# A change to a kernel

A Trainium2 kernel in Tile. Each change is traced through the code before it is run; then its result is given, and at the end why.

## The inputs

From the reference program:

~~~python
D_MODEL = 1024
BATCH = 1
SEQ = 1024
DEPTH = 1
GRID_W = 64
CTX_LEN = 256
EPS = 1e-6
F_GROUPS = 4
F_GROUP_DIM = 128
F_WIDTH = F_GROUPS * F_GROUP_DIM
DN_HEADS = 4
DN_DK = 128
DN_DV = 128
DN_WIDTH = DN_HEADS * DN_DV
DN_CONV = 3
DN_CHUNK = 64
MLA_HEADS = 8
MLA_Q_LORA = 384
MLA_KV_LORA = 256
MLA_NOPE = 64
MLA_ROPE = 32
MLA_V = 64
MLA_WIDTH = MLA_HEADS * MLA_V
ROPE_BASE = 10000.0
Q_BLOCK = 128
N_BRANCH = 3
BRANCH_WIDTH = 512
IN_WIDTHS = (F_WIDTH, F_WIDTH,
             DN_HEADS * DN_DK, DN_HEADS * DN_DK, DN_WIDTH, DN_WIDTH, 4 * DN_HEADS,
             MLA_Q_LORA, MLA_KV_LORA, MLA_ROPE, MLA_WIDTH,
             N_BRANCH * D_MODEL)
D_IN = 2 * F_WIDTH + 2 * DN_HEADS * DN_DK + 2 * DN_WIDTH + 4 * DN_HEADS + MLA_Q_LORA + MLA_KV_LORA + MLA_ROPE + MLA_WIDTH + N_BRANCH * D_MODEL
kernel_name = 'hybrid_fourier_deltanet_mla_diffusion_trunk'
_drawn_inputs = setup_inputs
def setup_inputs(seed: int = 0) -> dict:
    key = jax.random.key(seed)
    ks = jax.random.split(key, 24)
    f32 = jnp.float32
    def nrm(k, shape, fan_in):
        return jax.random.normal(k, shape, f32) * (fan_in ** -0.5)
    def gain(k, shape):
        return 1.0 + 0.02 * jax.random.normal(k, shape, f32)
    dt = jnp.exp(jax.random.uniform(ks[10], (DEPTH, 2, DN_HEADS), f32, math.log(1e-3), math.log(1e-1)))
    dn_dt_bias = dt + jnp.log(-jnp.expm1(-dt))
    dn_a_log = jnp.log(jax.random.uniform(ks[11], (DEPTH, 2, DN_HEADS), f32, 1.0, 16.0))
    return {
        'x': jax.random.normal(ks[0], (BATCH, SEQ, D_MODEL), f32),
        'c': jax.random.normal(ks[1], (BATCH, D_MODEL), f32),
        'ctx': jax.random.normal(ks[2], (BATCH, CTX_LEN, D_MODEL), f32),
        'c_ctx': jax.random.normal(ks[3], (D_MODEL,), f32),
        'w_mod': nrm(ks[4], (DEPTH, D_MODEL, 3 * D_MODEL), D_MODEL),
        'b_mod': 0.02 * jax.random.normal(ks[5], (DEPTH, 3 * D_MODEL), f32),
        'g_pre': gain(ks[6], (DEPTH, D_MODEL)),
        'g_post': gain(ks[7], (DEPTH, D_MODEL)),
        'w_in': nrm(ks[8], (DEPTH, D_MODEL, D_IN), D_MODEL),
        'f_w': nrm(ks[9], (DEPTH, F_GROUPS, F_GROUP_DIM, F_GROUP_DIM), F_GROUP_DIM),
        'dn_conv': nrm(ks[12], (DEPTH, DN_CONV, 2 * DN_HEADS * DN_DK + DN_WIDTH), DN_CONV),
        'dn_a_log': dn_a_log,
        'dn_dt_bias': dn_dt_bias,
        'dn_norm': gain(ks[13], (DEPTH, DN_DV)),
        'mla_q_norm': gain(ks[14], (DEPTH, MLA_Q_LORA)),
        'mla_w_uq': nrm(ks[15], (DEPTH, MLA_Q_LORA, MLA_HEADS * (MLA_NOPE + MLA_ROPE)), MLA_Q_LORA),
        'mla_kv_norm': gain(ks[16], (DEPTH, MLA_KV_LORA)),
        'mla_w_ukv': nrm(ks[17], (DEPTH, MLA_KV_LORA, MLA_HEADS * (MLA_NOPE + MLA_V)), MLA_KV_LORA),
        'w_branch': nrm(ks[18], (DEPTH, N_BRANCH, BRANCH_WIDTH, D_MODEL), BRANCH_WIDTH),
        'w_out': nrm(ks[19], (DEPTH, D_MODEL, D_MODEL), D_MODEL),
    }
def setup_inputs(seed=0):
    import zlib
    import numpy as np
    out = dict(_drawn_inputs(seed))
    spreads = {}
    factors = {'g_pre': 3.803, 'g_post': 5.822, 'dn_norm': 7.34, 'mla_q_norm': 8.0, 'mla_kv_norm': 8.0}
    for name, (base, spread) in spreads.items():
        noise = np.random.default_rng([zlib.crc32(name.encode()), seed]).standard_normal(out[name].shape)
        drawn = base * np.exp(spread * noise) if base else spread * noise
        out[name] = jnp.asarray(drawn.astype(out[name].dtype))
    for name, factor in factors.items():
        out[name] = (out[name] * factor).astype(out[name].dtype)
    return out
~~~

## The kernel

This version passes the check below. Parts that the changes do not touch are left out, as marked.

~~~python
from contextlib import ExitStack
import numpy as np
import concourse.bass as bass
import concourse.tile as tile
from concourse import mybir
FP32 = mybir.dt.float32
F32R = mybir.dt.float32r
AF = mybir.ActivationFunctionType
ALU = mybir.AluOpType
AX = mybir.AxisListType
PSUM = bass.MemoryType.PSUM
DRAM = bass.MemoryType.DRAM
P = 128
# ... lines 14 to 17 left out
EPS = 1e-6
H = 4
HM = 8
KR = 96
DVE_PL = ()
LAST_PL = (5, 7, 9)
# ... lines 24 to 31 stand in the diff
SH = 7
PFB, PHB = 8, 5
M_FX, M_FZ, M_Q, M_K, M_V, M_Z, M_CQ, M_CKV, M_MZ, M_G = 0, 4, 8, 12, 16, 20, 24, 27, 29, 33
M_SMALL = 57
NT_IN = 58
GROUP0 = (M_SMALL, M_K, M_K + 1, M_K + 2, M_K + 3, M_V, M_V + 1, M_V + 2, M_V + 3)
# ... lines 38 to 47 left out
MK_ID, MK_LE, MK_GE, MK_LT, MK_GT, MK_OFF, MK_DIAG = 0, 1, 2, 3, 4, 5, 8
NMK = 10
# ... lines 50 to 56 left out
def rope_const():
    rows = L // 64
    row = np.repeat(np.arange(rows, dtype=np.float32), 64)
    col = np.tile(np.arange(64, dtype=np.float32), rows)
    inv = (np.float32(10000.0) ** (-np.arange(8, dtype=np.float32) / np.float32(8))).astype(np.float32)
    ar, ac = row[:, None] * inv, col[:, None] * inv
    ang = np.concatenate([ar, ar, ac, ac], -1).astype(np.float32)
    sign = np.concatenate([-np.ones(8), np.ones(8), -np.ones(8), np.ones(8)]).astype(np.float32)
    cos = np.cos(ang).T.astype(np.float32)
    sin = (np.sin(ang) * sign).T.astype(np.float32)
# ... lines 67 to 81 left out
def cols(v, n):
    return np.ascontiguousarray(np.asarray(v).reshape(n, P).T)
PERM32 = np.concatenate([np.arange(8, 16), np.arange(0, 8), np.arange(24, 32), np.arange(16, 24)])
def prep(inp):
# ... lines 86 to 89 left out
    d["xT"] = np.ascontiguousarray(np.concatenate([x.T, f("ctx")[0].T], 1))
# ... lines 91 to 101 left out
    big = np.concatenate([w[:, o[0]:o[6]], w[:, o[7]:o[9]], w[:, o[10]:o[12]]], 1)
    kpe = w[:, o[9]:o[10]]
    small = np.concatenate([kpe, kpe[:, PERM32], w[:, o[6]:o[7]], np.zeros((1024, 48), w.dtype)], 1)
    d["win"] = np.concatenate([mtiles(big), mtiles(small)], 0)
# ... lines 106 to 116 left out
    d["mk"] = masks_const()
# ... lines 118 to 126 left out
    def tile(self, shape, dt, name, bufs=1):
        return self.of.get(name, self.rest).tile(shape, dt, name=name, bufs=bufs)
class K:
# ... lines 130 to 137 left out
    def bc(self, ap, shape):
        return ap.broadcast_to(shape)
    def split(self, raw, hi, lo):
        nc = self.nc
        if self.smode == "pool":
            nc.gpsimd.tensor_scalar(out=hi, in0=raw, scalar1=1.0, scalar2=None, op0=ALU.mult)
            nc.gpsimd.tensor_tensor(out=lo, in0=raw, in1=hi, op=ALU.subtract)
        else:
            nc.scalar.copy(out=hi, in_=raw)
            nc.gpsimd.tensor_tensor(out=lo, in0=raw, in1=hi, op=ALU.subtract)
# ... lines 148 to 162 left out
    def mm3(self, out, whi, wlo, rhi, rlo, ks, start=True, stop=True):
        nc = self.nc
        n = len(ks)
        for j, k in enumerate(ks):
# ... lines 167 to 169 left out
    def inproj_g(self, mt, ctx=False):
        hi, lo = self.wload(self.a["win"][mt], KT)
        if ctx:
            ps = self.psmm.tile([P, 512], FP32, name="mm", bufs=2)[:, 0:LC]
            self.mm3(ps, hi, lo, lambda k: self.hchi[:, k, :], lambda k: self.hclo[:, k, :], range(KT))
            yield ps
            return
        for c in range(2):
# ... lines 178 to 180 left out
            yield ps
    def inproj(self, mt, ctx=False):
        return list(self.inproj_g(mt, ctx))
    def build(self):
        with ExitStack() as es:
# ... lines 186 to 201 left out
            self.ybd = dr.tile([H, P, L], FP32, name="ybd")
            self.yad = dr.tile([H, P, L], FP32, name="yad")
# ... lines 204 to 206 left out
            self.zbd = dr.tile([H, P, L], FP32, name="zbd")
            self.tcd = dr.tile([8, P, L], FP32, name="tcd")
            self.mabd = dr.tile([8, P, L], FP32, name="mabd")
            self.kqd = dr.tile([H, 4, P, L], FP32, name="kqd")
# ... lines 211 to 213 left out
            self.keep = esk.enter_context(tc.tile_pool(name="keep", bufs=1))
            esc = ExitStack()
            hcp = esc.enter_context(tc.tile_pool(name="hcp", bufs=1, side="right"))
            self.hchi = hcp.tile([P, KT, LC], F32R, name="hchi")
            self.hclo = hcp.tile([P, KT, LC], F32R, name="hclo")
            esp = ExitStack()
            self.psmm = esp.enter_context(tc.tile_pool(name="psmm", bufs=2, space=PSUM))
# ... lines 221 to 227 stand in the diff
                    for h in range(H):
                        yield from self.lat_load(h)
                ld = loads()
                for i, _ in enumerate(self.gdn_ctx(pcs[1:5], pcs[5:9])):
                    for _ in range(FILLC[i % len(FILLC)] if i >= FC0 else 0):
                        next(ld, None)
                for _ in ld:
                    pass
            esc.close()
            with tc.tile_pool(name="fp", bufs=1, side="right", reuse_waits="tile") as self.fp:
                self.fourier()
            with ExitStack() as esg:
# ... lines 240 to 248 stand in the diff
            with tc.tile_pool(name="pre", bufs=1, side="right", reuse_waits="tile") as self.pre:
                self.merge_ab()
                esh.close()
                esq = ExitStack()
                self.kq = es.enter_context(tc.tile_pool(name="kq", bufs=1, reuse_waits="tile"))
# ... lines 254 to 259 left out
    def load_const(self):
# ... lines 261 to 265 left out
        self.mk = cp.tile([P, NMK, P], FP32, name="mk")
        nc.sync.dma_start(out=self.mk[:, 0], in_=a["mk"][:, 0])
# ... lines 268 to 283 left out
    def ipow(self, out, in_, e):
# ... lines 285 to 287 left out
        self.nc.gpsimd.tensor_tensor(out=out, in0=in_, in1=s.broadcast_to(n), op=ALU.pow)
    def prologue(self):
        nc, tc, a = self.nc, self.tc, self.a
        with ExitStack() as es:
            xp = es.enter_context(tc.tile_pool(name="xp", bufs=1, side="right"))
            xt = [xp.tile([P, LT], FP32, name=f"xt{k}") for k in range(KT)]
            sc = self.sc
            nc.scalar.activation(out=sc, in_=self.c2, func=AF.Tanh, scale=0.5)
            nc.vector.scalar_tensor_tensor(out=sc, in0=sc, scalar=1.0, in1=self.c2, op0=ALU.add, op1=ALU.mult)
            acc = xp.tile([P, LT], FP32, name="acc")
            def mod_part(s, b):
                row = self.mod_row(2 * s + b, 2, lambda: xp.tile([P, 1024], FP32, name="wm", bufs=4))
                rs = xp.tile([2, 512], FP32, name="mrow", bufs=1)
                nc.scalar.copy(out=rs, in_=row)
                ps = self.pp([P, 8]).rearrange("p (k j) -> p k j", j=2)
                for kk in range(4):
                    nc.tensor.transpose(out=ps[:, kk, :], in_=rs[:, kk * P:(kk + 1) * P],
                                        identity=self.mk[0:2, MK_ID, 0:2])
                ms = slice(8 * s + 4 * b, 8 * s + 4 * b + 4)
                nc.vector.scalar_tensor_tensor(out=self.mod[:, ms], in0=ps, scalar=0.5,
                                               in1=self.bmod[:, ms].unsqueeze(2).broadcast_to([P, 4, 2]),
                                               op0=ALU.mult, op1=ALU.add)
                if s == 1:
                    ks = slice(4 * b, 4 * b + 4)
                    nc.vector.scalar_tensor_tensor(out=self.gs[:, ks], in0=self.mod[:, ms], scalar=1.0,
                                                   in1=self.gpre[:, ks].unsqueeze(2).broadcast_to([P, 4, 2]),
# ... lines 314 to 336 left out
            for b, n in ((0, 4), (4, 4), (8, 2)):
                rp = self.g([P, n * P])
                for t in range(n):
                    dg = xp.tile([P, P], FP32, name="dg", bufs=4)
                    nc.vector.tensor_scalar(out=dg, in0=self.mk[:, MK_ID, :], scalar1=r10[:, b + t:b + t + 1], scalar2=None,
                                            op0=ALU.mult)
                    nc.tensor.matmul(rp[:, t * P:(t + 1) * P], self.ones, dg, start=True, stop=True)
                nc.scalar.copy(out=rb[:, b * P:(b + n) * P], in_=rp)
# ... lines 345 to 347 left out
            pl = [self.pp([P, 512]) for _ in range(2)]
# ... lines 349 to 352 left out
            for i in range(0, ng, 2):
                m = min(2, ng - i)
                nc.tensor.matmul(pc[i // 2][:, 0:m, :].rearrange("p a (b c) -> p (a b) c", c=P), zr,
                                 zr.unsqueeze(1).broadcast_to([P, 2 * m, P]), start=True, stop=False)
            for k in range(KT):
# ... lines 358 to 366 left out
                for j, sl, dhi, dlo in ((0, slice(0, L), self.hhi[:, k, :], self.hlo[:, k, :]),
# ... lines 368 to 370 left out
                    sh = self.mod[:, k, j:j + 1]
                    nc.scalar.activation(out=dhi, in_=hk[:, sl], func=AF.Identity, bias=sh)
                    nc.vector.scalar_tensor_tensor(out=dlo, in0=hk[:, sl], scalar=sh, in1=dhi,
                                                   op0=ALU.add, op1=ALU.subtract)
# ... lines 375 to 383 left out
            nc.sync.dma_start(out=self.mk[:, 1:], in_=a["mk"][:, 1:])
            nc.sync.dma_start(out=self.par, in_=a["par"])
            nc.sync.dma_start(out=self.rv, in_=a["rvec"][0:1, 0:16].broadcast_to([P, 16]))
# ... lines 387 to 411 left out
    def gates_ab(self, smc, sml):
        nc, gp, kp = self.nc, self.gp, self.keep
        sm = gp.tile([P, L], FP32, name="lk", bufs=2)
        smx = gp.tile([P, L], FP32, name="lk", bufs=2)
        nc.scalar.copy(out=smx[0:80, 0:LC], in_=smc[0:80])
        for c in range(2):
            nc.scalar.copy(out=sm[0:80, c * 512:(c + 1) * 512], in_=sml[c][0:80])
# ... lines 419 to 421 left out
        idn = self.mk[:, MK_ID, :]
# ... lines 423 to 426 left out
        nc.vector.tensor_tensor(out=x, in0=ab_ps[:, :, 0:8],
                                in1=self.rv[:, 8:16].unsqueeze(1).broadcast_to([P, 10, 8]), op=ALU.add)
        b = gp.tile([P, 10, 8], FP32, name="abb")
        nc.scalar.activation(out=b, in_=ab_ps[:, :, 8:16], func=AF.Exp, scale=-1.0)
        nc.vector.tensor_scalar(out=b, in0=b, scalar1=1.0, scalar2=None, op0=ALU.add)
        self.beta = kp.tile([P, 2, 10, H], FP32, name="beta")
# ... lines 433 to 436 left out
        nc.scalar.activation(out=ax, in_=ax, func=AF.Exp, scale=-1.0)
        nc.scalar.activation(out=ax, in_=ax, func=AF.Ln, bias=1.0)
        nc.vector.scalar_tensor_tensor(out=x, in0=x, scalar=0.0, in1=ax, op0=ALU.max, op1=ALU.add)
        ea = gp.tile([P, 8], FP32, name="ea")
        nc.scalar.activation(out=ea, in_=self.rv[:, 0:8], func=AF.Exp)
        nc.vector.tensor_scalar(out=ea, in0=ea, scalar1=-1.0, scalar2=None, op0=ALU.mult)
        self.gg = kp.tile([P, 2, 10, H], FP32, name="gg")
# ... lines 444 to 456 stand in the diff
            for d, g_ in enumerate((gf, gb)):
                nc.tensor.matmul(e_ps[:, row, d * 40:(d + 1) * 40], self.mk[:, mks[d], :], g_, start=True, stop=True)
        nc.tensor.matmul(e_ps[:, 2, :], self.ones, self.gg.rearrange("p d c h -> p (d c h)"), start=True, stop=True)
        self.ex = kp.tile([P, 3, 2, 10, H], FP32, name="ex")
        self.Sc = kp.tile([P, H, 2, P], FP32, name="Sc")
# ... lines 462 to 465 left out
    def t4(self, n=L):
        return self.gp.tile([P, L], FP32, name="t4", bufs=self.nb["t4"])[:, 0:n]
    def conv_part(self, p, cv, b, w):
        nc, m = self.nc, p.shape[1]
        nc.scalar.activation(out=cv[:, b:b + m], in_=p, func=AF.Copy, scale=w[:, 1:2])
# ... lines 471 to 474 left out
    def silu2(self, cv, out):
        th = self.t4()
        self.nc.scalar.activation(out=th, in_=cv, func=AF.Tanh, scale=0.5)
        self.nc.vector.scalar_tensor_tensor(out=out, in0=th, scalar=1.0, in1=cv, op0=ALU.add, op1=ALU.mult)
    def conv_silu(self, chunks, j, out):
        nc = self.nc
        cv = self.t4()
        w = self.conv[:, j, :]
        b = 512
        a = next(chunks)
# ... lines 485 to 487 left out
        yield
        p = next(chunks)
# ... lines 490 to 495 left out
    def k_rows(self, kT, al, tok, ktok, bk, beta, eD):
        nc, gp = self.nc, self.gp
        idn = self.mk[:, MK_ID, :]
        ssk = gp.tile([P, 8], FP32, name="ssk", bufs=2)
        for b in range(2):
# ... lines 501 to 503 left out
            nc.scalar.copy(out=ktok(b), in_=tp)
            sq = self.t4(512)
# ... lines 506 to 513 left out
        nc.vector.tensor_tensor(out=bk[:, 0], in0=beta, in1=rk2.unsqueeze(1).broadcast_to([P, 2, 8]), op=ALU.mult)
        nc.vector.tensor_scalar(out=bk[:, 1], in0=bk[:, 0], scalar1=-1.0, scalar2=None, op0=ALU.mult)
        nc.vector.tensor_tensor(out=bk[:, 2], in0=bk[:, 1], in1=eD, op=ALU.mult)
        return ivk
    def v_rows(self, vT, al, tok, vtok, ivk):
        nc = self.nc
        idn = self.mk[:, MK_ID, :]
        for b in range(2):
# ... lines 522 to 524 left out
            nc.vector.tensor_tensor(out=vtok(b), in0=tp, in1=ivk[:, 4 * b:4 * b + 4].unsqueeze(2).broadcast_to([P, 4, P]),
                                    op=ALU.mult)
    def lat_load(self, h):
        nc, gp = self.nc, self.gp
# ... lines 529 to 532 left out
        yield from self.conv_silu(self.inproj_g(M_K + h), 4 + h, kT)
# ... lines 534 to 537 left out
        yield
        vT = self.t4()
        yield from self.conv_silu(self.inproj_g(M_V + h), 8 + h, vT)
# ... lines 541 to 543 left out
        yield
        qT = gp.tile([P, L], FP32, name="lk", bufs=2)
        yield from self.conv_silu(self.inproj_g(M_Q + h), h, qT)
        nc.sync.dma_start(out=self.kqd[h, 1], in_=qT)
        sqq = self.t4()
# ... lines 549 to 553 left out
        yield
# ... lines 555 to 571 left out
        nc.vector.scalar_tensor_tensor(out=br, in0=ps, scalar=0.5, in1=br, op0=ALU.mult, op1=ALU.add)
        nc.sync.dma_start(out=self.gd[:, 512 * c:512 * c + 512], in_=br)
    def gdn_prep(self, kap, qap, gsl, bsl):
        nc, gp, mk = self.nc, self.gp, self.mk
        n = 4
# ... lines 577 to 610 stand in the diff
            if qap is not None:
                gq = self.pp(sh)
                for u in range(n):
                    nc.tensor.matmul(gq[:, u, :], kap(4 * hf + u), qap(4 * hf + u), start=True, stop=True)
                nc.vector.tensor_tensor(out=Qf[:, hs], in0=gq, in1=D, op=ALU.mult)
            yield
        Z16, R16 = yield from self.invert16(Y)
        yield
        Ms = []
        for hf in range(2):
            hs = slice(4 * hf, 4 * hf + 4)
            Ms.append((yield from self.invert(Y[:, hs], Z16[:, hs], R16[:, hs])))
            yield
        return [(Ms[u // 4][:, 0, u % 4, :], Ms[u // 4][:, 1, u % 4, :]) for u in range(8)], Qf
    def invert16(self, Y):
        nc, gp = self.nc, self.gp
        yd = self.dram.tile([8, 8, 16, 16], FP32, name="yd", bufs=2)
        for b in range(8):
            s = slice(16 * b, 16 * b + 16)
            nc.sync.dma_start(out=yd[b].rearrange("u r c -> r u c"), in_=Y[s, :, s])
        X = gp.tile([64, 16, 16], FP32, name="X16", bufs=1)
        nc.sync.dma_start(out=X, in_=yd.rearrange("b u r c -> (b u) r c"))
        XX = gp.tile([P, 16, 16], FP32, name="XX16", bufs=1)
        nc.vector.tensor_scalar(out=XX[0:64], in0=X, scalar1=-1.0, scalar2=None, op0=ALU.mult)
        nc.vector.tensor_scalar(out=XX[64:128].rearrange("p r c -> p c r"), in0=X, scalar1=-1.0, scalar2=None, op0=ALU.mult)
        N = gp.tile([P, 16, 16], FP32, name="N16", bufs=1)
        nc.vector.memset(N, 0.0)
        nc.vector.memset(N.rearrange("p a b -> p (a b)")[:, 0::17], 1.0)
        tmp = gp.tile([P, 16 * 16], FP32, name="tmp16", bufs=1)
        for i in range(14, -1, -1):
            m = 15 - i
            tv = tmp[:, 0:m * m].rearrange("p (j k) -> p j k", k=m)
            nc.vector.tensor_tensor(out=tv, in0=XX[:, i:i + 1, i + 1:16].broadcast_to([P, m, m]),
                                    in1=N[:, i + 1:16, i + 1:16].rearrange("p k j -> p j k"), op=ALU.mult)
            nc.vector.tensor_reduce(out=N[:, i, i + 1:16], in_=tv, axis=AX.X, op=ALU.add)
        yield
        O = gp.tile([P, 1024], FP32, name="big", bufs=1)[0:64].rearrange("p (r k c) -> p r k c", r=16, k=4)
        nc.vector.tensor_copy(out=O[:, :, 0, :], in_=N[0:64])
        nc.scalar.copy(out=O[:, :, 1, :], in_=N[64:128])
        nc.vector.tensor_copy(out=O[:, :, 2, :].rearrange("p r c -> p c r"), in_=N[64:128])
        nc.scalar.copy(out=O[:, :, 3, :].rearrange("p r c -> p c r"), in_=N[0:64])
        zd = self.dram.tile([8, 8, 16, 64], FP32, name="zd", bufs=2)
        nc.sync.dma_start(out=zd.rearrange("b u r c -> (b u) (r c)"), in_=O.rearrange("p r k c -> p (r k c)"))
        Z = gp.tile([P, 8, 4, 16], FP32, name="Z16", bufs=1)
        for b in range(8):
            nc.sync.dma_start(out=Z[16 * b:16 * b + 16].rearrange("r u k c -> r u (k c)"), in_=zd[b].rearrange("u r c -> r u c"))
        R = gp.tile([P, 8, 2, 16], FP32, name="R16", bufs=1)
        self.mix_r(Z, R, 0)
        return Z, R
    def mix_r(self, Z, R, i):
        nc = self.nc
        o, e = self.par[:, 4 * i:4 * i + 1], self.par[:, 4 * i + 1:4 * i + 2]
        Rf = R.rearrange("p a k s -> p a (k s)")
# ... lines 664 to 667 left out
    def invert(self, Y, Z, R):
        nc, gp, mk, par = self.nc, self.gp, self.mk, self.par
        n = 4
        sh = [P, n, P]
        for i, s in enumerate(LEVELS):
            o, e, no, ne = (par[:, 4 * i + j:4 * i + j + 1] for j in range(4))
            c = P // s
            off = mk[:, MK_OFF + i:MK_OFF + i + 1, :]
            Ym = gp.tile(sh, FP32, name="Ym", bufs=self.nb["Ym"])
            nc.gpsimd.tensor_tensor(out=Ym, in0=Y, in1=off.broadcast_to(sh), op=ALU.mult)
            V = self.pp([P, n, s])
            for u in range(n):
                nc.tensor.matmul(V[:, u, :], Ym[:, u, :], R[:, u, 1, :], start=True, stop=True)
            L2 = gp.tile(sh, FP32, name="L2", bufs=self.nb["Ym"])
            nc.vector.tensor_tensor(
                out=L2.rearrange("p a (c s) -> p a c s", s=s), in0=V.unsqueeze(2).broadcast_to([P, n, c, s]),
                in1=off.rearrange("p a (c s) -> p a c s", s=s).broadcast_to([P, n, c, s]), op=ALU.mult)
            last = s == 64
            AB = self.pp([P, n, 1 if last else 2, s])
            if not last:
                Vs = gp.tile([P, n * 32], FP32, name="Vs", bufs=1)[:, 0:n * s].rearrange("p (a s) -> p a s", s=s)
                nc.scalar.copy(out=Vs, in_=V)
                dg = mk[:, MK_DIAG + i:MK_DIAG + i + 1, :]
                L3 = gp.tile(sh, FP32, name="L3", bufs=1)
                nc.gpsimd.tensor_tensor(
                    out=L3.rearrange("p a (c s) -> p a c s", s=s), in0=R[:, :, 0:1, :].broadcast_to([P, n, c, s]),
                    in1=dg.rearrange("p a (c s) -> p a c s", s=s).broadcast_to([P, n, c, s]), op=ALU.mult)
            for u in range(n):
                nc.tensor.matmul(AB[:, u, 0, :], L2[:, u, :], R[:, u, 0, :], start=True, stop=True)
            if last:
                break
            for u in range(n):
                nc.tensor.matmul(AB[:, u, 1, :], L3[:, u, :], Vs[:, u, :], start=True, stop=True)
            Zn = gp.tile([P, 1024], FP32, name="big", bufs=1) if s == 32 else gp.tile([P, 512], FP32, name="Zn", bufs=1)
            Zn = Zn.rearrange("p (a k t s) -> p a k t s", a=n, k=4, t=2)
            T = gp.tile([P, 4 * n * 32], FP32, name="T", bufs=1)[:, 0:4 * n * s].rearrange(
                "p (e a k s) -> p e a k s", e=2, k=2, a=n)
            nc.scalar.activation(out=T[:, 0], in_=AB, func=AF.Copy, scale=no)
            nc.scalar.activation(out=T[:, 1], in_=AB, func=AF.Copy, scale=ne)
            zin = Z.rearrange("p a k s -> p (a k) s").unsqueeze(2)
            pm = par[:, 4 * i:4 * i + 2].rearrange("p (x t s) -> p x t s", x=1, s=1)
            nc.vector.tensor_tensor(out=Zn.rearrange("p a k t s -> p (a k) t s"), in0=zin.broadcast_to([P, 4 * n, 2, s]),
                                    in1=pm.broadcast_to([P, 4 * n, 2, s]), op=ALU.mult)
            nc.vector.tensor_tensor(out=Zn[:, :, 0:2, 1, :], in0=Zn[:, :, 0:2, 1, :], in1=T[:, 0], op=ALU.add)
            nc.vector.tensor_tensor(out=Zn[:, :, 2:4, 0, :], in0=Zn[:, :, 2:4, 0, :], in1=T[:, 1], op=ALU.add)
            Z = Zn.rearrange("p a k t s -> p a k (t s)")
            R = gp.tile([P, n, 2, 2 * s], FP32, name=f"Rn{s}", bufs=1)
            self.mix_r(Z, R, i + 1)
            yield
        M = gp.tile([P, 2, n, P], FP32, name="M", bufs=self.nb["M"])
        T = gp.tile([P, 4 * n * 32], FP32, name="T", bufs=1).rearrange("p (e a s) -> p e a s", e=2, a=n)
        nc.scalar.activation(out=T[:, 0], in_=AB[:, :, 0, :], func=AF.Copy, scale=no)
        nc.scalar.activation(out=T[:, 1], in_=AB[:, :, 0, :], func=AF.Copy, scale=ne)
        nc.vector.tensor_scalar(out=M[:, 0, :, 0:64], in0=Z[:, :, 0, :], scalar1=o, scalar2=None, op0=ALU.mult)
        nc.vector.scalar_tensor_tensor(out=M[:, 0, :, 64:128], in0=Z[:, :, 0, :], scalar=e, in1=T[:, 0],
                                       op0=ALU.mult, op1=ALU.add)
        nc.vector.scalar_tensor_tensor(out=M[:, 1, :, 0:64], in0=Z[:, :, 2, :], scalar=o, in1=T[:, 1],
                                       op0=ALU.mult, op1=ALU.add)
        nc.vector.tensor_scalar(out=M[:, 1, :, 64:128], in0=Z[:, :, 2, :], scalar1=e, scalar2=None, op0=ALU.mult)
        return M
    def gdn_step(self, st, c, S, kap, ktok, vtok, M, bkc, eg, eL, lat, last, al):
        nc, gp = self.nc, self.gp
        y = gp.tile([P, 2, P], FP32, name="y", bufs=2)
        if S is None:
            for dr in range(2):
                nc.vector.tensor_scalar(out=y[:, dr], in0=vtok(dr), scalar1=-1.0, scalar2=None, op0=ALU.mult)
        else:
            a = al([P, 2, P])
            for dr in range(2):
                nc.tensor.matmul(a[:, dr], kap(dr), S[:, dr], start=True, stop=True)
            for dr in range(2):
                nc.vector.scalar_tensor_tensor(out=y[:, dr], in0=a[:, dr], scalar=eg(dr), in1=vtok(dr),
                                               op0=ALU.mult, op1=ALU.subtract)
        w = al([P, 2, P])
        for dr in range(2):
            nc.tensor.matmul(w[:, dr], M(dr), y[:, dr], start=True, stop=True)
        if not last:
            u2 = gp.tile([P, 2, P], FP32, name="u2", bufs=2)
            for dr in range(2):
                nc.scalar.activation(out=u2[:, dr], in_=w[:, dr], func=AF.Copy, scale=bkc(2, dr))
# ... lines 748 to 750 left out
            Sn = st()
            for dr in range(2):
                if S is None:
                    nc.vector.tensor_copy(out=Sn[:, dr], in_=sp[:, dr])
                else:
                    nc.vector.scalar_tensor_tensor(out=Sn[:, dr], in0=S[:, dr], scalar=eL(dr), in1=sp[:, dr],
# ... lines 757 to 759 left out
        if lat is not None:
            qap, Qf, oacc, first, oss = lat
            u1 = gp.tile([P, 2, P], FP32, name="u1", bufs=2)
            Qm = gp.tile([P, 2, P], FP32, name="Qm", bufs=2)
            for dr, m_ in ((0, MK_LE), (1, MK_GE)):
                nc.gpsimd.tensor_tensor(out=Qm[:, dr], in0=self.mk[:, m_, :], in1=Qf[:, c[dr], :], op=ALU.mult)
                nc.scalar.activation(out=u1[:, dr], in_=w[:, dr], func=AF.Copy, scale=bkc(1, dr))
            oq = al([P, 4, P])
            for dr in range(2):
                nc.tensor.matmul(oq[:, 2 * dr], qap(dr), S[:, dr], start=True, stop=True)
                nc.tensor.matmul(oq[:, 2 * dr + 1], Qm[:, dr], u1[:, dr], start=True, stop=True)
            for dr in range(2):
                oc = oacc[:, c[dr], :]
                if first:
                    nc.scalar.activation(out=oc, in_=oq[:, 2 * dr], func=AF.Copy, scale=eg(dr))
                else:
                    nc.vector.scalar_tensor_tensor(out=oc, in0=oq[:, 2 * dr], scalar=eg(dr), in1=oc, op0=ALU.mult,
# ... lines 777 to 783 stand in the diff
        nc, gp = self.nc, self.gp
        idn = self.mk[:, MK_ID, :]
        zz = gp.tile([P, L], FP32, name="zz", bufs=1)
        nc.sync.dma_start(out=zz, in_=self.zbd[h])
        rq2 = gp.tile([P, 8], FP32, name="rqi", bufs=2)
        nc.vector.reciprocal(out=rq2, in_=self.rq2[:, h])
# ... lines 790 to 795 left out
        nc.vector.tensor_tensor(out=oacc, in0=oacc, in1=rr.unsqueeze(2).broadcast_to([P, 8, P]), op=ALU.mult)
        if YO:
            yield
# ... lines 799 to 806 left out
    def gdn_ctx(self, kps, vps):
        nc, gp, kp = self.nc, self.gp, self.keep
        self.bkl = kp.tile([P, H, 3, 2, 8], FP32, name="bkl")
        self.rq2 = kp.tile([P, H, 8], FP32, name="rq2")
        kT = gp.tile([P, H, LC], FP32, name="kTc")
        ktok = gp.tile([P, H, 2, P], FP32, name="ktokc")
        vtok = gp.tile([P, H, 2, P], FP32, name="vtokc")
        bk = gp.tile([P, 3, 2, 8], FP32, name="bkc")
# ... lines 815 to 818 left out
        vT = self.t4()
        for ps, j, out in ((kps, 4, kTf), (vps, 8, vT)):
            cv = self.t4()
            for h in range(H):
                self.conv_part(ps[h], cv, h * LC, self.conv[:, j + h, :])
            self.silu2(cv, out)
        ivk = self.k_rows(kTf, self.pp, tok, lambda b: ktok[:, :, b, :], bk,
                          self.beta[:, :, 8:10, :].rearrange("p d c h -> p d (c h)"),
# ... lines 827 to 833 stand in the diff
            for h in range(H):
                S[h] = self.gdn_step(
                    (lambda: gp.tile([P, 2, P], FP32, name="S", bufs=self.nb["S"])) if t == 0 else
                    (lambda: self.Sc[:, h]), c, S[h],
                    lambda dr: kT[:, h, c[dr] * P:(c[dr] + 1) * P], lambda dr: ktok[:, h, c[dr], :],
                    lambda dr: vtok[:, h, c[dr], :], lambda dr: M[c[dr] * 4 + h][dr],
                    lambda j, dr: bk[:, j, dr, 4 * c[dr] + h:4 * c[dr] + h + 1],
                    lambda dr: self.ex[:, 0, dr, 8 + c[dr], h:h + 1], lambda dr: self.ex[:, 2, dr, 8 + c[dr], h:h + 1],
                    None, False, self.pp)
                yield
    def gdn_lat(self):
        nc, gp = self.nc, self.gp
        def sl(c):
            return slice(c * P, (c + 1) * P)
        def prep(h):
            kT, qT, ktok, vtok = (gp.tile([P, L], FP32, name=n, bufs=b)
                                  for n, b in (("kT", 2), ("qT", 2), ("ktok", 1), ("vtok", 1)))
            for j, t in enumerate((kT, qT, ktok, vtok)):
# ... lines 852 to 858 stand in the diff
            oacc = gp.tile([P, 8, P], FP32, name="oacc", bufs=1)
            oss = gp.tile([P, 8], FP32, name="oss", bufs=2)
            S = self.Sc[:, h]
            for t in range(8):
                c = (t, 7 - t)
                S = self.gdn_step(
                    lambda: gp.tile([P, 2, P], FP32, name="S", bufs=self.nb["S"]), c, S,
                    lambda dr: kT[:, sl(c[dr])], lambda dr: ktok[:, sl(c[dr])], lambda dr: vtok[:, sl(c[dr])],
                    lambda dr: M[c[dr]][dr], lambda j, dr: bk[:, j, dr, c[dr]:c[dr] + 1],
                    lambda dr: self.ex[:, 0, dr, c[dr], h:h + 1], lambda dr: self.ex[:, 2, dr, c[dr], h:h + 1],
                    (lambda dr: qT[:, sl(c[dr])], Qf, oacc, t < 4, oss), t == 7, self.g)
# ... lines 870 to 875 stand in the diff
        def drive(p, s, fl):
            val, sd = None, s is None
            pd = p is None
            i = 0
            while not (pd and sd):
                if not sd:
                    sd = next(s, 0) == 0
                if not pd:
                    try:
                        next(p)
# ... lines 886 to 890 left out
        cur = drive(prep(0), None, FILL[0])
        for h in range(H):
            cur = drive(prep(h + 1) if h + 1 < H else None, scan(h, *cur), FILL[h + 1])
        go(1000)
    def fillers(self):
        yield from self.spill_in(M_Z, 4, self.zbd, "silu")
        yield from self.spill_in(M_CKV, 2, self.ckvd, ss=self.ssk)
        yield from self.spill_in(M_CQ, 3, self.cqd, ss=self.ssq)
        self.mla_scales()
        self.rope_k()
        yield from self.spill_in(M_MZ, 4, self.zcd, "silu")
        yield from self.spill_in(M_G + 16, 8, self.tcd, "tanh")
    def spill_in(self, m0, n, dst, mode="copy", ctx=False, ss=None):
        nc = self.nc
        for m in range(n):
            sq = []
            for c, ps in enumerate(self.inproj_g(m0 + m, ctx)):
                w = ps.shape[1]
                def stage():
                    return self.t4(w) if ctx else self.gp.tile([P, 512], FP32, name="st", bufs=self.nb["st"])
                st = stage()
                if mode == "copy":
                    nc.scalar.copy(out=st, in_=ps)
                else:
                    nc.scalar.activation(out=st, in_=ps, func=AF.Tanh, scale=0.5)
                    if mode == "silu":
                        nc.vector.scalar_tensor_tensor(out=st, in0=st, scalar=1.0, in1=ps, op0=ALU.add, op1=ALU.mult)
                if ss is not None:
# ... lines 919 to 921 left out
                nc.sync.dma_start(out=dst[m][:, b:b + w], in_=st)
                yield
            if ss is not None:
# ... lines 925 to 932 left out
        nc, gp = self.nc, self.gp
# ... lines 934 to 946 left out
    def rope_k(self):
        nc, gp = self.nc, self.gp
        def st():
            return gp.tile([P, 512], FP32, name="st", bufs=self.nb["st"])
        for b in range(0, L, 512):
            k, r, t = st(), st(), st()
# ... lines 953 to 955 left out
            nc.scalar.copy(out=t[0:32], in_=k[32:64])
            nc.gpsimd.tensor_tensor(out=t[0:32], in0=t[0:32], in1=k[0:32], op=ALU.add)
            nc.sync.dma_start(out=self.kpd[:, b:b + 512], in_=t[0:32])
    def fourier(self):
# ... lines 960 to 972 left out
        for g in range(4):
            fx = fp.tile([P, L], FP32, name="fx", bufs=2)
            for c, ps in enumerate(self.inproj(M_FX + g)):
                nc.scalar.copy(out=fx[:, c * 512:(c + 1) * 512], in_=ps)
            X = fp.tile([P, 8, 2, P], FP32, name="X", bufs=1)
            for t in range(0, 8, 2):
# ... lines 979 to 982 left out
                nc.scalar.copy(out=X[:, t:t + 2].rearrange("p t a b -> p t (a b)"), in_=ps)
# ... lines 984 to 988 left out
            ad, sb = ALU.add, ALU.subtract
# ... lines 990 to 1025 left out
            for c, z in enumerate(self.inproj(M_FZ + g)):
                zs = zz[:, c * 512:(c + 1) * 512]
                nc.scalar.activation(out=zs, in_=z, func=AF.Tanh, scale=0.5)
# ... lines 1029 to 1037 left out
    def merge_ab(self):
        nc, tc, a = self.nc, self.tc, self.a
        with ExitStack() as es:
# ... lines 1041 to 1046 left out
            for j in range(8):
                yh[j], yl[j] = (mp.tile([P, L], F32R, name=f"y{n}{j}") for n in "hl")
                st = tile4()
                nc.sync.dma_start(out=st, in_=(self.yad if j < 4 else self.ybd)[j % 4])
                nc.scalar.copy(out=yh[j], in_=st)
                nc.vector.tensor_tensor(out=yl[j], in0=st, in1=yh[j], op=ALU.subtract)
            for m in range(8):
                mg = tile4()
                for b in range(2):
                    t = tile4()
                    for c, gps in enumerate(self.inproj(M_G + 8 * b + m)):
                        nc.scalar.activation(out=t[:, c * 512:(c + 1) * 512], in_=gps, func=AF.Tanh, scale=0.5)
# ... lines 1059 to 1073 left out
    def hilo(self, src, gain, hi, lo):
        nc = self.nc
        nc.scalar.activation(out=hi, in_=src, func=AF.Copy, scale=gain)
        nc.vector.scalar_tensor_tensor(out=lo, in0=src, scalar=gain, in1=hi, op0=ALU.mult, op1=ALU.subtract)
    def ck_prep(self, tile4):
        nc, pre = self.nc, self.pre
        self.ckh, self.ckl = (pre.tile([P, 2, LT], F32R, name=n) for n in ("ckh", "ckl"))
        for k in range(2):
            for b, w in ((0, L), (L, LC)):
                st = tile4()[:, 0:w]
                nc.sync.dma_start(out=st, in_=self.ckvd[k][:, b:b + w])
                self.hilo(st, self.kvn[:, k:k + 1], self.ckh[:, k, b:b + w], self.ckl[:, k, b:b + w])
        self.wvh, self.wvl = (pre.tile([P, 2, 512], F32R, name=n) for n in ("wvh", "wvl"))
        st = tile4().rearrange("p (k c) -> p k c", k=2)
        nc.sync.dma_start(out=st, in_=self.a["wuv"])
        self.split(st, self.wvh, self.wvl)
    def qkv(self):
        nc, tc, a, qk = self.nc, self.tc, self.a, self.qk
        self.V = [p.tile([P, 10, 4, P], F32R, name=f"V{i}", bufs=1) for i, p in enumerate((self.kq, qk))]
        self.Kt = [[qk.tile([KR + 1, LT], F32R, name=f"K{par}{j}") for j in range(2)] for par in range(2)]
        dr = self.dram
# ... lines 1095 to 1097 left out
        with ExitStack() as es:
# ... lines 1099 to 1103 left out
            nc.sync.dma_start(out=rkb, in_=self.rkd.rearrange("(o t) p -> o (t p)", o=1).broadcast_to([P, LT]))
            aqb = up.tile([P, L], FP32, name="aqb")
            nc.sync.dma_start(out=aqb, in_=self.aqd.rearrange("(o t) p -> o (t p)", o=1).broadcast_to([P, L]))
# ... lines 1107 to 1109 left out
            def up_tile(wsrc, kt, rh, rl, w):
                hi, lo = self.wload(wsrc, kt)
                for c in range(0, w, 512):
                    d = min(c + 512, w)
                    ps = self.pss.tile([P, 512], FP32, name="st", bufs=3)[:, 0:d - c]
                    self.mm3(ps, hi, lo, lambda k: rh[:, k, c:d], lambda k: rl[:, k, c:d], range(kt))
                    yield c, d, ps
# ... lines 1117 to 1119 left out
            for par in range(2):
                kh, kl = self.Kt[par]
                nc.scalar.copy(out=kh[64:96, :], in_=kpe)
                nc.gpsimd.tensor_tensor(out=kl[64:96, :], in0=kpe, in1=kh[64:96, :], op=ALU.subtract)
# ... lines 1124 to 1137 left out
            def qp_tile(t):
                f, g = cst(L), cst(L)
                for i, o in enumerate((f, g)):
# ... lines 1141 to 1144 left out
            for t in range(4):
                k_tile(t)
                if t < 3:
                    st = cst(L)
                    nc.sync.dma_start(out=st, in_=self.cqd[t])
                    self.hilo(st, self.qn_g[:, t:t + 1], cqh[:, t, :], cql[:, t, :])
# ... lines 1151 to 1162 left out
            for t in range(10):
# ... lines 1164 to 1169 left out
                for g in range(2):
                    for par in range(2):
                        hi = self.V[g][:, t, par::2, 64 * par:64 * par + 64]
                        lo = self.V[g][:, t, par::2, 64 - 64 * par:128 - 64 * par]
                        nc.scalar.activation(out=hi, in_=pv[:, g, par::2, :], func=AF.Copy, scale=r)
                        nc.vector.scalar_tensor_tensor(out=lo, in0=pv[:, g, par::2, :], scalar=r, in1=hi, op0=ALU.mult,
                                                       op1=ALU.subtract)
            self.shift(0)
    def load_k(self, h):
# ... lines 1179 to 1182 left out
        nc.scalar.copy(out=kh, in_=f)
        nc.vector.tensor_tensor(out=kl, in0=f, in1=kh, op=ALU.subtract)
    def load_q(self, n):
# ... lines 1186 to 1192 left out
        nc.scalar.copy(out=qh, in_=f)
        nc.vector.tensor_tensor(out=ql, in0=f, in1=qh, op=ALU.subtract)
# ... lines 1195 to 1212 left out
    def shift(self, n):
# ... lines 1214 to 1217 left out
        for i in range(4):
            nc.tensor.transpose(out=ps[:, i * P:i * P + P], in_=m4[:, i:i + 1], identity=self.mk[:, MK_ID, :])
        nc.scalar.activation(out=self.Qt[n][0][KR:KR + 1, :], in_=ps, func=AF.Copy, scale=-1.0)
    def attend(self):
# ... lines 1222 to 1224 left out
        with ExitStack() as es:
# ... lines 1226 to 1228 left out
            def weights(n, kt):
# ... lines 1230 to 1232 left out
                ps = pss.tile([P, 512], FP32, name="st", bufs=3)
# ... lines 1234 to 1312 left out
    def final(self):
        nc, tc, a = self.nc, self.tc, self.a
        with ExitStack() as es:
            fp = es.enter_context(tc.tile_pool(name="fin", bufs=1, side="right", reuse_waits="tile"))
# ... lines 1317 to 1342 left out
            gg = fp.tile([P, L], FP32, name="gg")
# ... lines 1344 to 1385 left out
~~~

## The check

Each version is built for the chip and then run in the instruction-level simulator with its race detector on. The run must end, and the outputs must be finite and agree with the reference within bounds. A version can fail by a data race, a semaphore race, a deadlock, NaN or inf, wrong values, a read of memory that it has not written, or a refusal by the build. The simulator fills memory that was never written with NaN and refuses most reads of bytes that still belong to an earlier tile. Tile gives a tile its slot at its first write; tiles of one tag take their slots in the order in which the code first writes them, while other ready work may be reordered; a deadlock over slots is found when the kernel is built.

## Change 1, to the kernel above

~~~diff
--- before.py
+++ after.py
@@ -24,8 +24,9 @@
 WB = (2, 3)
 YR, YO = 0, 1
 XB, XD = 6, 0
+RACT, BACT = (0, 1), ()
 FILLC, FC0 = (2,), 0
-FILL = ((1,), (1, 0, 1), (1, 0, 1), (1, 0, 1), (1,))
+FILL = ((0,), (1,0,0,0,0,0,0,0,0,0,0), (1,0,0,0,0,0,0,0,0,0,0), (1,0,0,0,0,0,0,0,0,0,0), (0,))
 F2 = 8
 PEAKS = (2, 2, 2, 2, 2, 0, 0, 0, 0, 0)
 LAG = 4
@@ -221,7 +222,7 @@
             self.psg = esp.enter_context(tc.tile_pool(name="psg", bufs=3, space=PSUM))
             small_l, pcs = self.prologue()
             with tc.tile_pool(name="gpc", bufs=1, side="right", reuse_waits="tile") as self.gp:
-                self.nb = {"t4": 4, "R": 2, "Rr": 2, "Ym": 1, "M": 2, "S": 4}
+                self.nb = {"t4": 4, "R": 2, "Ym": 1, "M": 2, "S": 4}
                 self.gates_ab(pcs[0], small_l)
                 def loads():
                     yield from self.spill_in(M_CKV, 2, self.ckvd, ctx=True, ss=self.ssk)
@@ -240,9 +241,9 @@
                 ga, gb, gc = (esg.enter_context(tc.tile_pool(name=n, bufs=1, side="right", reuse_waits="tile"))
                               for n in ("gla", "glb", "glc"))
                 self.gp = Pools([(ga, ("kT", "qT", "ktok", "vtok", "oacc")),
-                                 (gb, ("R", "Rr", "D", "Y", "X16", "XX16", "N16", "tmp16", "big", "Z16", "R16", "Ym", "L2", "Vs",
+                                 (gb, ("R", "D", "Y", "X16", "XX16", "N16", "tmp16", "big", "Z16", "R16", "Ym", "L2", "Vs",
                                        "L3", "Zn", "T", "Rn16", "Rn32"))], gc)
-                self.nb = {"R": 2, "Rr": 2, "Ym": 1, "M": 4, "S": 2, "st": 4}
+                self.nb = {"R": 2, "Ym": 1, "M": 4, "S": 2, "st": 4}
                 self.gdn_lat()
             esp.close()
             esk.close()
@@ -444,13 +445,6 @@
         nc.vector.tensor_tensor(out=self.gg.rearrange("p d c h -> p c d h"), in0=x.rearrange("p c (d h) -> p c d h", d=2),
                                 in1=ea.rearrange("p (o d h) -> p o d h", o=1, d=2).broadcast_to([P, 10, 2, H]),
                                 op=ALU.mult)
-        self.ggl = kp.tile([P, 2, 10, H], FP32, name="ggl")
-        gh = gp.tile([P, 2, 10, H], F32R, name="ggh")
-        nc.vector.tensor_copy(out=gh, in_=self.gg)
-        nc.vector.tensor_tensor(out=self.ggl, in0=self.gg, in1=gh, op=ALU.subtract)
-        self.mkr = kp.tile([P, 2, P], F32R, name="mkr")
-        for j, m in enumerate((MK_GT, MK_LT)):
-            nc.scalar.copy(out=self.mkr[:, j, :], in_=self.mk[:, m, :])
         e_ps = self.pp([P, 3, 80])
         gf, gb = (self.gg[:, d].rearrange("p c h -> p (c h)") for d in range(2))
         for row, mks in ((0, (MK_LE, MK_GE)), (1, (MK_GT, MK_LT))):
@@ -577,34 +571,32 @@
         sh = [P, n, P]
         def mb(i):
             return mk[:, i:i + 1, :].broadcast_to(sh)
-        def msc(m_, col):
+        def msc(m_, col, act):
             r = gp.tile(sh, FP32, name="R", bufs=self.nb["R"])
-            nc.gpsimd.tensor_tensor(out=r, in0=mb(m_), in1=col.unsqueeze(2).broadcast_to(sh), op=ALU.mult)
+            if act:
+                for u in range(n):
+                    nc.scalar.activation(out=r[:, u, :], in_=mk[:, m_, :], func=AF.Copy, scale=col[:, u:u + 1])
+            else:
+                nc.gpsimd.tensor_tensor(out=r, in0=mb(m_), in1=col.unsqueeze(2).broadcast_to(sh), op=ALU.mult)
             return r
         Y = gp.tile([P, 8, P], FP32, name="Y", bufs=1)
         Qf = gp.tile([P, 8, P], FP32, name="Qf", bufs=2) if qap is not None else None
         for hf in range(2):
             hs = slice(4 * hf, 4 * hf + 4)
+            rs = [msc(m_r, gsl(hf, dr), dr in RACT) for dr, m_r in enumerate((MK_LE, MK_GE))]
+            if YR:
+                yield
             diff = self.pp(sh)
-            for dr, (m_l, m_r) in enumerate(((0, MK_LE), (1, MK_GE))):
-                for j in range(2):
-                    r = gp.tile(sh, F32R, name="Rr", bufs=self.nb["Rr"]) if qap is not None else \
-                        gp.tile([P, 512], F32R, name="T", bufs=1).rearrange("p (a b) -> p a b", a=n)
-                    col = gsl(j, hf, dr)
-                    if j == 0:
-                        nc.gpsimd.tensor_tensor(out=r, in0=mb(m_r), in1=col.unsqueeze(2).broadcast_to(sh), op=ALU.mult)
-                    else:
-                        for u in range(n):
-                            nc.scalar.activation(out=r[:, u, :], in_=mk[:, m_r, :], func=AF.Copy, scale=col[:, u:u + 1])
-                    nc.tensor.matmul(diff, self.mkr[:, m_l, :], r, start=dr + j == 0, stop=dr + j == 2)
+            for dr, m_l in enumerate((MK_GT, MK_LT)):
+                nc.tensor.matmul(diff, mk[:, m_l, :], rs[dr], start=dr == 0, stop=dr == 1)
             D = gp.tile(sh, FP32, name="D", bufs=1)
             nc.scalar.activation(out=D, in_=diff, func=AF.Exp)
             gr = self.pp(sh)
             for u in range(n):
                 ks = kap(4 * hf + u)
                 nc.tensor.matmul(gr[:, u, :], ks, ks, start=True, stop=True)
-            b0 = msc(MK_LT, bsl(hf, 0))
-            b1 = msc(MK_GT, bsl(hf, 1))
+            b0 = msc(MK_LT, bsl(hf, 0), 0 in BACT)
+            b1 = msc(MK_GT, bsl(hf, 1), 1 in BACT)
             nc.gpsimd.tensor_tensor(out=b0, in0=b0, in1=b1, op=ALU.add)
             nc.gpsimd.tensor_tensor(out=b0, in0=b0, in1=D, op=ALU.mult)
             nc.vector.tensor_tensor(out=Y[:, hs], in0=gr, in1=b0, op=ALU.mult)
@@ -777,7 +769,7 @@
                                                    op1=ALU.add)
                 nc.vector.tensor_tensor(out=oc, in0=oq[:, 2 * dr + 1], in1=oc, op=ALU.add)
                 if not first:
-                    jk = gp.tile([P, P], FP32, name="jk", bufs=1)
+                    jk = gp.tile([P, P], FP32, name="jk", bufs=2)
                     nc.scalar.activation(out=jk, in_=oc, func=AF.Square, accum_out=oss[:, c[dr]:c[dr] + 1])
         return Sn
     def gdn_out(self, h, oacc, r):
@@ -827,7 +819,7 @@
                           self.ex[:, 1, :, 8:10, :].rearrange("p d c h -> p d (c h)"))
         self.v_rows(vT, self.pp, tok, lambda b: vtok[:, :, b, :], ivk)
         M, _ = yield from self.gdn_prep(lambda u: kT[:, u % 4, (u // 4) * P:(u // 4 + 1) * P], None,
-                             lambda j, hf, dr: (self.gg, self.ggl)[j][:, dr, 8 + hf, :], lambda hf, dr: bk[:, 0, dr, 4 * hf:4 * hf + 4])
+                             lambda hf, dr: self.gg[:, dr, 8 + hf, :], lambda hf, dr: bk[:, 0, dr, 4 * hf:4 * hf + 4])
         S = [None] * H
         for t in range(2):
             c = (t, 1 - t)
@@ -852,7 +844,7 @@
                 nc.sync.dma_start(out=t, in_=self.kqd[h, j])
             bk = self.bkl[:, h]
             M, Qf = yield from self.gdn_prep(lambda u: kT[:, sl(u)], lambda u: qT[:, sl(u)],
-                                  lambda j, hf, dr: (self.gg, self.ggl)[j][:, dr, 4 * hf:4 * hf + 4, h],
+                                  lambda hf, dr: self.gg[:, dr, 4 * hf:4 * hf + 4, h],
                                   lambda hf, dr: bk[:, 0, dr, 4 * hf:4 * hf + 4])
             return kT, qT, ktok, vtok, bk, M, Qf
         def scan(h, kT, qT, ktok, vtok, bk, M, Qf):
@@ -870,6 +862,7 @@
                 yield
             yield from self.gdn_out(h, oacc, oss)
         fill = self.fillers()
+        for _ in range(8): next(fill)
         def go(n):
             for _ in range(n):
                 next(fill, None)
~~~

### Trace

1. Hunks in order.
 - Constants: `RACT, BACT = (0, 1), ()` are added. `FILL` becomes `(0,)`, three 11-entry tuples with a single 1, and `(0,)`.
 - `self.nb` in `gpc` and in the lat pools loses `"Rr"`, and the `glb` name list loses `"Rr"`.
 - `gates_ab` loses `self.ggl`, `ggh` and `self.mkr`.
 - `gdn_prep`: `msc` gains `act`. The four F32R matmuls into `diff` become two FP32 ones from tag `R`, with `mk` as stationary operand.
 - `gdn_step`: `jk` goes from 1 to 2 slots.
 - The `gsl` lambdas in `gdn_ctx` and `gdn_lat` lose `j`.
 - `gdn_lat`: eight `next(fill)` run before anything else.

2. Names. `ggl` was read only through `(self.gg, self.ggl)[j]` in the two lambdas, and both are rewritten. `mkr` was read only in the old `diff` matmul. `nb["Rr"]` was read only in the removed tile call. The printed lines hold no other use. `gsl(hf, dr)` has two arguments, matching `lambda hf, dr`. All three `msc` calls pass three arguments. `dr in RACT` is True for 0 and 1, while `0 in BACT` and `1 in BACT` are False.

3. Does `diff` keep its value? The old sum was, for dr=0, `mkr[:,0]` = GT against LE·(rounded gg) plus LE·ggl, and for dr=1, `mkr[:,1]` = LT against GE·gg in two parts. In the new loop `enumerate((MK_GT, MK_LT))` gives dr=0 GT against `rs[0]` = LE·gg and dr=1 LT against `rs[1]` = GE·gg. The pairing is identical. With both operands FP32, the hi/lo split that served F32R is not needed, so dropping the `ggl` term loses nothing: `rs` carries the whole `gg`. The masks hold 0 and 1 in both forms.

4. Flags and bank. dr=0 has start=True, stop=False; dr=1 has start=False, stop=True. `diff` is [P,4,P], 512 fp32 = 2048 bytes, one bank. The Trainium skill's PSUM page says the first matmul clears the written bits of the bank and the second accumulates, which is this case. No other start falls between the two in `diff`'s bank, because the tile owns a whole bank. The moving operand has 512 columns, which is the stated maximum for every dtype. FP32 operands on both sides already occur in `gr` and in `e_ps`, so there is no mixed-dtype pair.

5. Operands of the ACT form. `nc.scalar.activation(out=r[:, u, :], in_=mk[:, m_, :], func=AF.Copy, scale=col[:, u:u + 1])`: out is [P,128], in is [P,128], scale is [P,1] FP32 in SBUF. For ctx hf=0, dr=0 the column is `gg[:, 0, 8, :]`, shape [P,4]. For ctx hf=1, dr=1 it is `gg[:, 1, 9, :]`. For lat h=3, hf=1, dr=1 it is `gg[:, 1, 4:8, 3]`, [P,4] at step 4, and each u takes one element. `gg` is [P,2,10,4], so chunk indices reach 9 and no bound is passed. `gg` is written in `gates_ab` before `gdn_ctx`, and `mk[:, 1:]` is loaded in the prologue. A full write of `r` needs u = 0..3, which the loop does, so the matmul reads no unwritten byte.

6. Slots of tag `R`, 2 of them, both in ctx and lat. hf=0: `rs[0]` takes slot 0 and `rs[1]` slot 1. Both must be live before the first matmul, and two slots suffice. `b0` needs slot 0, free after the dr=0 matmul; `b1` needs slot 1, free after the dr=1 matmul. Neither matmul depends on `b0` or `b1`.
 hf=1: `rs[1]` on ACT waits for `b0`'s last reader, the VectorE multiply into `Y[:, hs]`. That multiply waits on `gr` (PE) and on the Pool multiply by D, which waits on the ACT Exp of hf=0. The Exp stands earlier in ACT's order than `rs[1]` of hf=1, so there is no circle. `rs[0]` waits for `b1`, released by the Pool add.
 The next head repeats this. `D` has one slot: the Exp of hf=1 waits for the Pool multiply and, in lat, for `Qf[:, hs]` of hf=0 on VectorE, which needs `gq`. All of these precede it.

7. Could the interleaved scan close a circle through ACT? The scan's ACT copies read `w` and `oq`, which depend on already prepared M. Nothing in the scan takes tag `R`, and the prep's PSUM requests per half remain `diff`, `gr`, `gq`, in the same order. `YR` is 0, so no new yield splits `rs` from `diff`.

8. Tag `T` in ctx: the old branch took `T` for the r tiles. Now only `invert` takes it, with `4 * n * 32` = 512 elements. One writer family fewer, and no reader of the old tile remains.

9. Fillers. Is `zbd` written before `gdn_out` reads it? `spill_in(M_Z, 4, self.zbd, "silu")`: m=0 yields after c=0 and after c=1; ss is None, so no yield belongs to the `ss` branch. Trip 1 writes zbd[0] columns 0:512, trip 2 columns 512:1024, trip 5 starts zbd[2], and trip 8 ends zbd[3]. The eight calls thus cover all four heads before `drive(prep(0), ...)`. The read `in_=self.zbd[h]` comes later in program order for every h, so the RAW dependency is traced. This count matters, since `FILL[0]` = `(0,)` and one fill per eleven trips would otherwise leave head 0 unwritten.

10. Do the remaining fillers finish? M_CKV gives 4 chunks, M_CQ 6, M_MZ 8, M_G 16. The scans consume only a few; `go(1000)` drains the rest, `mla_scales` and `rope_k` included, before `gdn_lat` returns and before `merge_ab` or `esh.close()`. `hhi` and `hlo` are still alive then. The use of `fl` lies in left-out lines 886 to 890; tuples of length 1 and 3 both worked there, while length 11 and an entry of 0 have the same kind.

11. Can a suspended filler hold something others need? After call 8 the M_Z weights have both chunks read. Later, a pause after c=0 leaves `hi`, `lo` to be read by c=1. During `drive` only the fillers call `wload` among the printed lines, so no one waits for those slots. The eight early chunks rotate `st` (4) and `mm` (2), released by their own DMA and ACT/VectorE reads. `self.gp` is assigned before `gdn_lat`, and `st` falls to `glc`.

12. `jk` with 2 slots: it is a write-only scratch, and `oss[:, c[dr]:c[dr]+1]` columns differ per write (t=4: 4 and 3; t=7: 7 and 0). `first` is t<4, so t=4..7 fill columns 4,3,5,2,6,1,7,0: all eight.

13. Space: `jk` adds 512 B in `glc`. `Rr` frees 2×2048 B in `glb`. `keep` loses 320+1024 B, and `gpc` loses 320 B plus `Rr` where it was never allocated. No pool set grows in total.

14. Weighing. No fault was found. The riskiest new access is the `zbd[h]` read under the thinned fill schedule, closed by `for _ in range(8): next(fill)` matching 4 tiles × 2 chunks. Next is the two-live `R` pair, closed by the Exp and multiply preceding the next half. The remaining doubt lies in unseen uses of the removed names. The forecast is that the version passes.

Verdict before the run: it passes the check (chance of passing: 92 in 100).

### Result

The version passed the check.

## Why change 1 passed

A near version produced NaN or inf:

~~~text
NonfiniteError: zbd_93 has 131072 nan elements, 100%
~~~

From that version to this one:

~~~diff
--- before.py
+++ after.py
@@ -27,5 +27,5 @@
 RACT, BACT = (0, 1), ()
 FILLC, FC0 = (2,), 0
-FILL = ((0,), (0,), (0,), (0,), (0,))
+FILL = ((0,), (1,0,0,0,0,0,0,0,0,0,0), (1,0,0,0,0,0,0,0,0,0,0), (1,0,0,0,0,0,0,0,0,0,0), (0,))
 F2 = 8
 PEAKS = (2, 2, 2, 2, 2, 0, 0, 0, 0, 0)
@@ -863,4 +863,5 @@
             yield from self.gdn_out(h, oacc, oss)
         fill = self.fillers()
+        for _ in range(8): next(fill)
         def go(n):
             for _ in range(n):
~~~

The weakest place is the order of writer and reader of `zbd`. `gdn_out` loads `in_=self.zbd[h]` at the end of each head's scan, while the only printed writer is the filler `spill_in(M_Z, 4, self.zbd, "silu")`. Tile derives dependencies from the order in which the code issues accesses, so a store issued after the load cannot feed it.

`for _ in range(8): next(fill)` keeps this right. `M_Z` makes 4 tiles of 2 chunks, with one `yield` after each chunk's store and none from the `ss` branch. Eight steps therefore store all of `zbd` before `drive(prep(0), None, FILL[0])`, whatever `FILL` says.

The near version lacks that line and has only zeros in `FILL`. On the printed lines its fillers then run in `go(1000)`, after every scan; the exact use of `fl` is left out. Its message, `zbd_93 has 131072 nan elements, 100%`, fits: 128 × 1024 = 131072 is one head's slice, wholly unwritten. Which head was read is not named; head 0 is likely.

`FILL` also differs between the two. Whether the sparse schedule alone, without the eight steps, would pass is not run.

The FP32 rewrite of `diff` keeps the pairs GT with LE and LT with GE, and carries the full `gg`.

On a chip. No chip run of this version is shown, and a pass in the simulator leaves that open.

The trace in hindsight. The forecast was right, and step 9 decided it with a correct count: 4 tiles × 2 chunks = 8 yields.

Step 9 is false in "would otherwise leave head 0 unwritten". `FILL[1]` starts with 1, so a filler step may store columns 0:512 of `zbd[0]` early; the sure statement is that nothing printed guarantees both chunks. The wholly unwritten slice belongs to the all-zero `FILL`.

Step 6 is false in "Both must be live before the first matmul": the dr=0 matmul reads only `rs[0]`. Two slots suffice either way.

Step 10 rested on left-out lines 886 to 890 for `fl`, and step 2 on unseen uses of the removed names; the pass settles both for the simulator.

To carry over. When a change thins or moves background work driven by a generator, count its yields up to the last store of each buffer and check that they are issued before the first load of that buffer.
